# A change to a kernel

A Trainium2 kernel in Tile for eight cores. Each change is traced through the code before it is run; then its result is given, and at the end why.

## The inputs

From the reference program:

~~~python
D_MODEL = 1024
BATCH = 1
SEQ = 256
DEPTH = 2
HEAD_DIM = 64
N_HEADS_A = D_MODEL // (2 * HEAD_DIM)
N_HEADS_B = D_MODEL // (2 * HEAD_DIM)
N_KV_B = max(1, N_HEADS_B // 4)
GROUP_B = N_HEADS_B // N_KV_B
MIX_WIDTH = (N_HEADS_A + N_HEADS_B) * HEAD_DIM
DILATED_CONFIGS = ((128, 1), (512, 4), (2048, 16))
SWA_RADIUS = 128
N_BUCKETS = 32
MAX_DISTANCE = 1024
D_FF = ((8 * D_MODEL // 3 + 127) // 128) * 128
PLE_DIM = 256
EPS = 1e-6
QBLOCK = 128
NEG = -1e30
QKV_WIDTHS = (N_HEADS_A * HEAD_DIM, N_HEADS_A * HEAD_DIM, N_HEADS_A * HEAD_DIM,
              N_HEADS_B * HEAD_DIM, N_KV_B * HEAD_DIM, N_KV_B * HEAD_DIM)
QKV_WIDTH = sum(QKV_WIDTHS)
kernel_name = "hybrid_dilated_swa_macaron_encoder"
_drawn_inputs = setup_float32
def setup_float32(seed: int = 0) -> dict:
    key = jax.random.key(0)
    ks = jax.random.split(key, 20)
    f32 = jnp.float32
    def nrm(k, shape):
        return jax.random.normal(k, shape, f32)
    def w(k, shape, fan_in):
        return nrm(k, shape) * fan_in ** -0.5
    def gain(k, shape):
        return 1.0 + 0.05 * nrm(k, shape)
    return {
        "x": nrm(ks[0], (BATCH, SEQ, D_MODEL)),
        "p": nrm(ks[1], (DEPTH, BATCH, SEQ, PLE_DIM)),
        "rel_bias": 0.5 * nrm(ks[2], (N_BUCKETS, N_HEADS_A + N_HEADS_B)),
        "norm_ffn1": gain(ks[3], (DEPTH, D_MODEL)),
        "ffn1_w_in": w(ks[4], (DEPTH, D_MODEL, 2 * D_FF), D_MODEL),
        "ffn1_w_out": w(ks[5], (DEPTH, D_FF, D_MODEL), D_FF),
        "norm_mix": gain(ks[6], (DEPTH, D_MODEL)),
        "w_qkv": w(ks[7], (DEPTH, D_MODEL, QKV_WIDTH), D_MODEL),
        "q_norm_a": gain(ks[8], (DEPTH, HEAD_DIM)),
        "k_norm_a": gain(ks[9], (DEPTH, HEAD_DIM)),
        "q_norm_b": gain(ks[10], (DEPTH, HEAD_DIM)),
        "k_norm_b": gain(ks[11], (DEPTH, HEAD_DIM)),
        "sink_b": 0.5 * nrm(ks[12], (DEPTH, N_HEADS_B)),
        "w_o": w(ks[13], (DEPTH, MIX_WIDTH, D_MODEL), MIX_WIDTH),
        "norm_ffn2": gain(ks[14], (DEPTH, D_MODEL)),
        "ffn2_w_in": w(ks[15], (DEPTH, D_MODEL, 2 * D_FF), D_MODEL),
        "ffn2_w_out": w(ks[16], (DEPTH, D_FF, D_MODEL), D_FF),
        "norm_ple": gain(ks[17], (DEPTH, D_MODEL)),
        "w_ple_gate": w(ks[18], (DEPTH, D_MODEL, D_MODEL), D_MODEL),
        "w_ple_proj": w(ks[19], (DEPTH, PLE_DIM, D_MODEL), PLE_DIM),
    }
def setup_float32(seed=0):
    import zlib
    import numpy as np
    out = dict(_drawn_inputs(seed))
    spreads = {}
    factors = {'norm_mix': 3.77,
     'q_norm_a': 8.0,
     'k_norm_a': 8.0,
     'q_norm_b': 8.0,
     'k_norm_b': 8.0,
     'sink_b': 8.0,
     'norm_ple': 4.935}
    for name, (base, spread) in spreads.items():
        noise = np.random.default_rng([zlib.crc32(name.encode()), seed]).standard_normal(out[name].shape)
        drawn = base * np.exp(spread * noise) if base else spread * noise
        out[name] = __import__('jax').numpy.asarray(drawn.astype(out[name].dtype))
    for name, factor in factors.items():
        out[name] = (out[name] * factor).astype(out[name].dtype)
    return out
def setup_inputs():
    return {k: jnp.asarray(v).astype(jnp.bfloat16) for k, v in setup_float32(0).items()}
~~~

## The kernel

This version passes the check below. Lines that stand in the diff are not repeated here, as marked.

~~~python
import math
import numpy as np
import concourse.bass as bass
import concourse.tile as tile
from concourse import mybir
F = mybir.ActivationFunctionType
A = mybir.AluOpType
AX = mybir.AxisListType
BF = mybir.dt.bfloat16
F32 = mybir.dt.float32
F16 = mybir.dt.float16
I32 = mybir.dt.int32
U16 = mybir.dt.uint16
# ... lines 14 to 20 stand in the diff
def input_shard_spec():
    return {
        "ffn1_w_out": (None, ALL, None),
        "ffn2_w_out": (None, ALL, None),
        "w_o": (None, None, ALL),
        "w_ple_gate": (None, None, ALL),
        "w_ple_proj": (None, None, ALL),
    }
def _buckets():
    rel = np.arange(512) - 255
    n = np.abs(rel)
    nf = np.maximum(n, 1).astype(np.float32)
    large = 8 + (np.log(nf / np.float32(8)) / np.float32(math.log(128.0)) * np.float32(8)).astype(np.int32)
    large = np.minimum(large, 15)
    b = np.where(rel > 0, 16, 0) + np.where(n < 8, n, large)
    one = np.zeros((32, 512), np.float32)
    one[b, np.arange(512)] = 1.0
    return one
def _masks():
    i = np.arange(256)[:, None]
    j = np.arange(256)[None, :]
    d = np.abs(i - j)
    n = (d <= 64).astype(np.int32) + ((i - j) % 4 == 0) + ((i - j) % 16 == 0)
    a = np.where(n > 0, np.log(np.maximum(n, 1).astype(np.float64)), NEG)
    b = np.where(d <= 128, 0.0, NEG)
# ... lines 46 to 56 stand in the diff
        tp = es.enter_context(tc.sbuf_pool(name="temps", bufs=2))
        ps_gu = es.enter_context(tc.psum_pool(name="ps_gu", bufs=3))
# ... lines 59 to 124 stand in the diff
            kv = spid // 4
# ... lines 126 to 180 stand in the diff
        V.tensor_copy(gains[:], gps[:])
# ... lines 182 to 209 stand in the diff
            return st
        def half_rstd(st):
# ... lines 212 to 229 stand in the diff
            th = tp.tile([P, FF], F32, name="th")
# ... lines 231 to 238 stand in the diff
                T.transpose(tps[0:n, k, :], act[:, k * P : k * P + n], ident16[:])
            actT = tp.tile([P, 3, P], F16, name="actT")
            S.copy(actT[:, 0:2, :], tps[:, 0:2, :])
            V.tensor_copy(actT[0:96, 2, :], tps[0:96, 2, :])
            part = tp.tile([P, 8, P], F16, name="part")
            for q in range(2):
                fo = ps_fo.tile([P, 4, P], F32, name="fo", tag="fo")
                for m in range(4):
                    c = (4 * q + m) * P
                    for k in range(3):
                        n = min(P, FF - k * P)
                        T.matmul(
# ... lines 251 to 330 stand in the diff
            V.tensor_scalar(kT[:, h, :], tps[:, 1, :], kgf[:, l : l + 1], None, op0=A.mult)
# ... lines 332 to 364 stand in the diff
                for a in range(2):
                    T.transpose(tps[:, kt, a, :], p[:, a, kt * P : (kt + 1) * P], ident16[:])
            S.copy(pT[:, 0], tps[:, 0])
            V.tensor_copy(pT[:, 1], tps[:, 1])
# ... lines 369 to 401 stand in the diff
                V.tensor_copy(snkf[:, l : l + 1], snk[:, bass.ds(vpid + 8 * l, 1)])
            scr = nc.dram_tensor("bias_scratch", [2, P, 512], BF)
            for a in range(2):
                tab = tp.tile([32, P], BF, name="tab")
                V.tensor_copy(tab[:], rel[:, bass.ds(vpid + 8 * a, 1)].broadcast_to([32, P]))
                gp = ps_gu.tile([P, 512], F32, name="gp", tag="gu")
# ... lines 408 to 480 stand in the diff
~~~

## The check

Each version is built for the chip and then run in the instruction-level simulator with its race detector on. The run must end, and the outputs must be finite and agree with the reference within bounds. A version can fail by a data race, a semaphore race, a deadlock, NaN or inf, wrong values, a read of memory that it has not written, or a refusal by the build. The simulator fills memory that was never written with NaN and refuses most reads of bytes that still belong to an earlier tile. Tile gives a tile its slot at its first write; tiles of one tag take their slots in the order in which the code first writes them, while other ready work may be reordered; a deadlock over slots is found when the kernel is built. The race detector takes semaphore waits and drains, with what follows from them, as order. Queue order serves between TensorE's matmuls and transposes, except in the row-tile case below; on another engine it does not order a compute instruction's write after an earlier compute instruction's read, whatever the distance. It also counts as data races, when nothing orders them, two engines on one PSUM bank and 32-partition quadrant, reads included; two matmuls from different row tiles of one tiling mode into one bank and quadrant; and two Pool instructions in which different Q7 cores both read or both write the same 16 partitions, the cores being counted from each operand's start partition. A wait on an engine's compute instruction covers its earlier compute instructions. Most reads of SBUF or PSUM bytes last written under another tensor's name are refused, padding included.

## Change 1, to the kernel above

~~~diff
--- before.py
+++ after.py
@@ -14,7 +14,7 @@
 P = 128
 EPS = 1e-6
 NEG = -1e30
-XW = 264
+LW = 136
 FF = 352
 GROUPS = [list(range(8))]
 ALL = ("core_a", "core_b", "hbm")
@@ -46,11 +46,13 @@
     m = np.stack([a, b], axis=1).astype(np.float32)
     return np.ascontiguousarray(m.reshape(2, 128, 2, 256).transpose(1, 0, 2, 3))
 def kernel(tc, ins, outs):
+    import contextlib
+    import ml_dtypes
     nc = tc.nc
     V, S, T, G, SP = nc.vector, nc.scalar, nc.tensor, nc.gpsimd, nc.sync
     spid = SP.partition_id()
     vpid = V.partition_id()
-    import contextlib
+    bf16 = ml_dtypes.bfloat16
     with contextlib.ExitStack() as es:
         cp = es.enter_context(tc.sbuf_pool(name="const", bufs=1))
         wp = es.enter_context(tc.sbuf_pool(name="weights", bufs=1))
@@ -59,66 +61,55 @@
         ps_fo = es.enter_context(tc.psum_pool(name="ps_fo", bufs=2))
         ps_tr = es.enter_context(tc.psum_pool(name="ps_tr", bufs=1))
         ps_sm = es.enter_context(tc.psum_pool(name="ps_sm", bufs=2))
-        every = []
+        KINDS = ["a1", "hi", "lo", "ao", "x2", "a2", "xp", "xo"]
+        every = {}
         for l in range(2):
-            for st in range(7):
-                wide = st == 1
-                dt = U16 if wide else BF if (l == 1 and st == 6) else F16
+            for kd in KINDS:
+                dt = {"hi": BF, "lo": U16}.get(kd, F16)
+                if l == 1 and kd == "xo":
+                    dt = BF
                 for h in range(2):
-                    every.append(cp.tile([P, 8, XW if wide else P], dt, name=f"every{l}{st}{h}"))
+                    every[l, kd, h] = cp.tile([P, 8, LW if kd == "lo" else P], dt, name=f"every_{kd}{l}{h}")
+        slots = {key: i for i, key in enumerate(every)}
         cc = es.enter_context(
-            tc.collective(replica_groups=GROUPS, shared_outs=[e[:] for e in every], sems=28)
+            tc.collective(replica_groups=GROUPS, shared_outs=[e[:] for e in every.values()], sems=len(every))
         )
-        count = [0]
-        def gather(msg):
-            i = count[0]
-            count[0] += 1
-            inc = cc.remote_dma_broadcast_einops(
-                every[i][:], msg[:], remote_sem=cc.sems[i], repeat="R p f -> S p R f"
-            )
-            cc.wait_inc(cc.sems[i], inc, acquire=[every[i][:]])
-            return every[i]
-        def alltoall(src):
-            i = count[0]
-            count[0] += 1
-            inc = cc.remote_dma_broadcast_einops(
-                every[i][:], src[:], remote_sem=cc.sems[i], rearrange="R p S f -> S p R f"
-            )
-            cc.wait_inc(cc.sems[i], inc, acquire=[every[i][:]])
-            return every[i]
-        xr = cp.tile([P, 2, 1024], BF, name="xr")
-        for h in range(2):
-            SP.dma_start(out=xr[:, h, :], in_=ins["x"][0, h * P : (h + 1) * P, :])
-        nrm = cp.tile([64, P], BF, name="nrm")
-        for n, key in enumerate(["norm_ffn1", "norm_mix", "norm_ffn2", "norm_ple"]):
-            S.dma_start(
-                out=nrm[16 * n : 16 * (n + 1), :], in_=ins[key][:, :].rearrange("l (k p) -> (l k) p", p=P)
-            )
-        rel = cp.tile([32, 16], BF, name="rel")
-        S.dma_start(out=rel[:], in_=ins["rel_bias"][:, :])
-        import ml_dtypes
-        onehot_d = nc.inline_tensor(_buckets().astype(ml_dtypes.bfloat16), name="onehot_const")
-        mask_d = nc.inline_tensor(_masks(), name="mask_const")
-        ident_d = nc.inline_tensor(np.eye(128, dtype=np.float32).astype(ml_dtypes.bfloat16), name="ident_const")
-        identf_d = nc.inline_tensor(np.eye(128, dtype=np.float32), name="identf_const")
-        ident = cp.tile([P, P], BF, name="ident")
-        S.dma_start(out=ident[:], in_=ident_d[:, :])
+        def exchange(key, src, **pattern):
+            dst, sem = every[key], cc.sems[slots[key]]
+            inc = cc.remote_dma_broadcast_einops(dst[:], src[:], remote_sem=sem, **pattern)
+            cc.wait_inc(sem, inc, acquire=[dst[:]])
+            return dst
+        def gather(l, kd, h, msg):
+            return exchange((l, kd, h), msg, repeat="R p f -> S p R f")
+        def alltoall(l, kd, h, src):
+            return exchange((l, kd, h), src, rearrange="R p S f -> S p R f")
+        es.enter_context(tc.manual_schedule())
+        pending = []
+        SYNC = mybir.DependencyInfo(mybir.DependencyClass.Sync, mybir.DependencyReason.DATA)
+        def later(out, src):
+            pending.append((out, src))
+        def pace(n, after=None):
+            for _ in range(min(n, len(pending))):
+                out, src = pending.pop(0)
+                d = SP.dma_start(out=out, in_=src)
+                if after is not None:
+                    tc.add_manual_dep(d.ins, after.ins.name, SYNC, reason="pace the loads")
         W = {}
         def load_in(l, f):
             w = W["in", l, f] = wp.tile([P, 8, 2 * FF], BF, name=f"win{l}{f}", tag="win", bufs=3)
             src = ins[f"ffn{f}_w_in"][l].rearrange("(k p) c -> p k c", p=P)
             for k in range(0, 8, 2):
                 for g in range(2):
-                    SP.dma_start(
-                        out=w[:, k : k + 2, g * FF : (g + 1) * FF],
-                        in_=src[:, k : k + 2, bass.ds(spid * FF + g * 2816, FF)],
+                    later(
+                        w[:, k : k + 2, g * FF : (g + 1) * FF],
+                        src[:, k : k + 2, bass.ds(spid * FF + g * 2816, FF)],
                     )
         def load_out(l, f):
             w = W["out", l, f] = wp.tile([P, 3, 1024], BF, name=f"wout{l}{f}", tag="wout", bufs=3)
             src = ins[f"ffn{f}_w_out"][l]
             for k in range(3):
                 n = min(P, FF - k * P)
-                SP.dma_start(out=w[0:n, k, :], in_=src[k * P : k * P + n, :])
+                later(w[0:n, k, :], src[k * P : k * P + n, :])
         def load_qkv(l):
             w = W["qkv", l] = wp.tile([P, 8, 384], BF, name=f"wqkv{l}")
             src = ins["w_qkv"][l].rearrange("(k p) c -> p k c", p=P)
@@ -126,55 +117,81 @@
             for j, at in enumerate(
                 [spid * 64, spid * 64 + 1536, spid * 64 + 512, kv * 64 + 2048, spid * 64 + 1024, kv * 64 + 2176]
             ):
-                SP.dma_start(out=w[:, :, j * 64 : (j + 1) * 64], in_=src[:, :, bass.ds(at, 64)])
+                later(w[:, :, j * 64 : (j + 1) * 64], src[:, :, bass.ds(at, 64)])
         def load_o(l):
             w = W["o", l] = wp.tile([P, 8, P], BF, name=f"wo{l}")
             for a in range(2):
-                SP.dma_start(
-                    out=w[64 * a : 64 * (a + 1), :, :],
-                    in_=ins["w_o"][l, 512 * a : 512 * (a + 1)].rearrange("(k p) c -> p k c", p=64),
+                later(
+                    w[64 * a : 64 * (a + 1), :, :],
+                    ins["w_o"][l, 512 * a : 512 * (a + 1)].rearrange("(k p) c -> p k c", p=64),
                 )
-        def load_ple(l):
+        def load_gate(l):
             w = W["gate", l] = wp.tile([P, 8, P], BF, name=f"wgate{l}")
-            SP.dma_start(out=w[:], in_=ins["w_ple_gate"][l].rearrange("(k p) c -> p k c", p=P))
-        load_in(0, 1)
-        load_out(0, 1)
+            src = ins["w_ple_gate"][l].rearrange("(k p) c -> p k c", p=P)
+            for k in range(0, 8, 4):
+                later(w[:, k : k + 4, :], src[:, k : k + 4, :])
+        def load_pp(l):
+            later(pr[:, l], ins["p"][l, 0].rearrange("(t p) c -> p t c", p=P))
+            later(wproj[:, l], ins["w_ple_proj"][l].rearrange("(k p) c -> p k c", p=P))
+        onehot_d = nc.inline_tensor(_buckets().astype(bf16), name="onehot_const")
+        mask_d = nc.inline_tensor(_masks(), name="mask_const")
+        ident_d = nc.inline_tensor(np.eye(128, dtype=np.float32).astype(bf16), name="ident_const")
+        identf_d = nc.inline_tensor(np.eye(128, dtype=np.float32), name="identf_const")
+        ident = cp.tile([P, P], BF, name="ident")
+        nrm = cp.tile([64, P], BF, name="nrm")
+        rel = cp.tile([32, 16], BF, name="rel")
         onehot = cp.tile([32, 512], BF, name="onehot")
-        S.dma_start(out=onehot[:], in_=onehot_d[:, :])
         qg = cp.tile([P, 2], BF, name="qg")
         kg = cp.tile([P, 2], BF, name="kg")
+        snk = cp.tile([P, 16], BF, name="snk")
+        identf = cp.tile([P, P], F32, name="identf")
+        pr = cp.tile([P, 2, 2, 256], BF, name="pr")
+        wproj = cp.tile([P, 2, 2, P], BF, name="wproj")
+        bias = cp.tile([P, 2, 2, 256], F32, name="bias")
+        S.dma_start(out=ident[:], in_=ident_d[:, :])
+        for n, key in enumerate(["norm_ffn1", "norm_mix", "norm_ffn2", "norm_ple"]):
+            S.dma_start(
+                out=nrm[16 * n : 16 * (n + 1), :], in_=ins[key][:, :].rearrange("l (k p) -> (l k) p", p=P)
+            )
+        xr = cp.tile([P, 2, 1024], BF, name="xr")
+        SP.dma_start(out=xr[:, 0, :], in_=ins["x"][0, 0:P, :])
+        load_in(0, 1)
+        pace(2)
+        SP.dma_start(out=xr[:, 1, :], in_=ins["x"][0, P : 2 * P, :])
+        load_out(0, 1)
+        load_qkv(0)
+        pace(len(pending))
+        S.dma_start(out=rel[:], in_=ins["rel_bias"][:, :])
+        S.dma_start(out=onehot[:], in_=onehot_d[:, :])
+        S.dma_start(out=identf[:], in_=identf_d[:, :])
         for t, nm in ((qg, "q_norm"), (kg, "k_norm")):
             for a, s in enumerate("ab"):
                 S.dma_start(out=t[64 * a : 64 * (a + 1), :], in_=ins[f"{nm}_{s}"][:, :].rearrange("l e -> e l"))
-        snk = cp.tile([P, 16], BF, name="snk")
         S.dma_start(out=snk[:], in_=ins["sink_b"][:, :].flatten().unsqueeze(0).broadcast_to([P, 16]))
-        load_qkv(0)
+        for t in range(2):
+            later(bias[:, t], mask_d[:, t])
         load_o(0)
-        mask = cp.tile([P, 2, 2, 256], F32, name="mask")
-        S.dma_start(out=mask[:], in_=mask_d[:, :, :, :])
-        identf = cp.tile([P, P], F32, name="identf")
-        S.dma_start(out=identf[:], in_=identf_d[:, :])
         load_in(0, 2)
         load_out(0, 2)
-        load_ple(0)
-        pr = cp.tile([P, 2, 2, 256], BF, name="pr")
-        wproj = cp.tile([P, 2, 2, P], BF, name="wproj")
-        for l in range(2):
-            SP.dma_start(out=pr[:, l], in_=ins["p"][l, 0].rearrange("(t p) c -> p t c", p=P))
-            SP.dma_start(out=wproj[:, l], in_=ins["w_ple_proj"][l].rearrange("(k p) c -> p k c", p=P))
+        load_gate(0)
+        load_pp(0)
         load_in(1, 1)
         load_out(1, 1)
         load_qkv(1)
         load_o(1)
         load_in(1, 2)
         load_out(1, 2)
-        load_ple(1)
+        load_gate(1)
+        load_pp(1)
         ones = cp.tile([P, 1], BF, name="ones")
         V.memset(ones[:], 1.0)
+        mhalf = cp.tile([P, 4], F32, name="mhalf")
+        V.memset(mhalf[:], -0.5)
+        qT = cp.tile([P, 2, 2, P], F32, name="qT")
+        V.memset(qT[:], 0.0)
+        kT = cp.tile([P, 2, P], F32, name="kT")
         ident16 = cp.tile([P, P], F16, name="ident16")
         V.tensor_copy(ident16[:], ident[:])
-        mhalf = cp.tile([P, 1], F32, name="mhalf")
-        V.memset(mhalf[:], -0.5)
         gps = ps_tr.tile([P, 64], BF, name="gps", tag="tr")
         T.transpose(gps[:], nrm[:], ident[0:64, 0:64])
         gains = cp.tile([P, 64], F32, name="gains")
@@ -182,28 +199,25 @@
         mygain = cp.tile([P, 2], F32, name="mygain")
         for l in range(2):
             V.tensor_copy(mygain[:, l : l + 1], gains[:, bass.ds(vpid + 16 + 8 * l, 1)])
-        def prescale(w, n, l):
-            for k in range(8):
+        def prescale(w, n, l, ks=range(8)):
+            for k in ks:
                 c = 16 * n + 8 * l + k
                 V.tensor_scalar(w[:, k, :].bitcast(F16), w[:, k, :], gains[:, c : c + 1], None, op0=A.mult)
         resid = [tp.tile([P, P], F32, name="resid", bufs=4) for h in range(2)]
-        xT = []
-        for h in range(2):
-            t = cp.tile([P, 8, P], BF, name=f"xT{h}")
+        xT = [cp.tile([P, 8, P], BF, name=f"xT{h}") for h in range(2)]
+        def load_x(h):
             for q in range(2):
-                xps = ps_gu.tile([P, 4, P], BF, name="xps", tag="gu")
+                xps = ps_fo.tile([P, 4, P], BF, name="xps", tag="fo")
                 for k in range(4):
                     c = 4 * q + k
                     T.transpose(xps[:, k, :], xr[:, h, c * P : (c + 1) * P], ident[:])
-                if q == 0:
-                    S.copy(t[:, 0:4, :], xps[:])
-                else:
-                    V.tensor_copy(t[:, 4:8, :], xps[:])
-            V.tensor_copy(resid[h][:], t[:, bass.ds(vpid, 1), :].squeeze(1))
-            xT.append(t)
-        def mean_square(xT):
+                S.copy(xT[h][:, 4 * q : 4 * q + 4, :], xps[:])
+            V.tensor_copy(resid[h][:], xT[h][:, bass.ds(vpid, 1), :].squeeze(1))
+        def squares(xT):
             sq = tp.tile([P, 8, P], BF, name="sq")
             V.tensor_tensor(sq[:], xT[:], xT[:], op=A.mult)
+            return sq
+        def row_sums(sq):
             st = ps_sm.tile([P, 1], F32, name="st", tag="sm")
             for k in range(8):
                 T.matmul(st[:], lhsT=sq[:, k, :], rhs=ones[:], start=(k == 0), stop=(k == 7))
@@ -212,18 +226,21 @@
             v4 = tp.tile([P, 1], F32, name="v4")
             V.tensor_scalar(v4[:], st[:], 4.0 / 1024, 4 * EPS, op0=A.mult, op1=A.add)
             rh = tp.tile([P, 1], F32, name="rh")
-            G.tensor_tensor(rh[:], v4[:], mhalf[:], op=A.pow)
+            G.tensor_tensor(rh[:], v4[:], mhalf[:, 0:1], op=A.pow)
             return v4, rh
-        def ffn_partial(l, f, xT):
-            w, wo = W["in", l, f], W["out", l, f]
-            st = mean_square(xT)
+        def ffn_in(l, f, xT):
+            w = W["in", l, f]
+            sq = squares(xT)
             g = ps_gu.tile([P, FF], F32, name="g", tag="gu")
             u = ps_gu.tile([P, FF], F32, name="u", tag="gu")
-            for c, o in ((0, g), (1, u)):
+            def mm(c, o):
                 for k in range(8):
                     T.matmul(
-                        o[:], lhsT=xT[:, k, :], rhs=w[:, k, c * FF : (c + 1) * FF].bitcast(F16), start=(k == 0), stop=(k == 7)
+                        o[:], lhsT=xT[:, k, :], rhs=w[:, k, c * FF : (c + 1) * FF].bitcast(F16),
+                        start=(k == 0), stop=(k == 7),
                     )
+            mm(0, g)
+            st = row_sums(sq)
             v4, rh = half_rstd(st)
             rq = tp.tile([P, 1], F32, name="rq")
             V.reciprocal(rq[:], v4[:])
@@ -231,8 +248,12 @@
             S.activation(th[:], g[:], F.Tanh, scale=rh[:])
             a = tp.tile([P, FF], F32, name="a")
             V.scalar_tensor_tensor(a[:], th[:], 1.0, g[:], op0=A.add, op1=A.mult)
+            mm(1, u)
             act = tp.tile([P, FF], F16, name="act")
             V.scalar_tensor_tensor(act[:], a[:], rq[:], u[:], op0=A.mult, op1=A.mult)
+            return act
+        def ffn_out(l, f, act):
+            wo = W["out", l, f]
             tps = ps_tr.tile([P, 3, P], F16, name="tps", tag="tr")
             for k in range(3):
                 n = min(P, FF - k * P)
@@ -251,80 +272,78 @@
                             fo[:, m, :], lhsT=wo[0:n, k, c : c + P], rhs=actT[0:n, k, :], start=(k == 0), stop=(k == 2)
                         )
                 if q == 0:
-                    V.tensor_copy(part[:, 0:4, :], fo[:])
+                    S.copy(part[:, 0:4, :], fo[:])
                 else:
-                    S.copy(part[:, 4:8, :], fo[:])
-            return part
-        def update(h, delta, name):
-            msg = cp.tile([P, P], F16, name=f"msg_{name}{h}")
-            V.tensor_tensor(msg[:], delta[:], resid[h][:], op=A.add)
-            new = tp.tile([P, P], F32, name="resid", bufs=4)
-            V.tensor_tensor(new[:], delta[:], resid[h][:], op=A.add)
-            resid[h] = new
-            return msg
-        def update_wide(h, delta, l):
-            new = tp.tile([P, P], F32, name="resid", bufs=4)
-            V.tensor_tensor(new[:], delta[:], resid[h][:], op=A.add)
-            resid[h] = new
-            msg = cp.tile([P, XW], U16, name=f"msg_mix{l}{h}")
-            sq = tp.tile([P, P], BF, name="sqo", bufs=1)
-            S.activation(sq[:], new[:], F.Square)
-            y = tp.tile([P, P], F32, name="y")
-            V.tensor_scalar(y[:], new[:], mygain[:, l : l + 1], None, op0=A.mult)
-            V.tensor_copy(msg[:, 0:P].bitcast(BF), y[:])
-            V.tensor_tensor(msg[:, P : 2 * P].bitcast(BF), y[:], msg[:, 0:P].bitcast(BF), op=A.subtract)
-            st = ps_sm.tile([P, 1], F32, name="sto", tag="sm")
-            T.matmul(st[:], lhsT=sq[:], rhs=ones[:], start=True, stop=True)
-            nc.any.memset(msg[:, 258:XW], 0)
-            S.copy(msg[:, 256:258].bitcast(F32), st[:])
-            return msg
+                    S.copy(part[:, 4:6, :], fo[:, 0:2, :])
+                    last = V.tensor_copy(part[:, 6:8, :], fo[:, 2:4, :])
+            return part, last
         def summed(parts):
             s = ps_sm.tile([P, P], F32, name="s", tag="sm")
             for r in range(8):
                 T.matmul(s[:], lhsT=ident16[:], rhs=parts[:, r, :], start=(r == 0), stop=(r == 7))
             return s
-        def rsqrt(v, n):
-            y = tp.tile([P, n], F32, name="rs_y")
-            sh = tp.tile([P, n], I32, name="rs_sh")
-            V.tensor_scalar(sh[:], v[:].bitcast(I32), 1, None, op0=A.arith_shift_right)
-            V.tensor_scalar(y[:].bitcast(I32), sh[:], -1.0, float(0x5F3759DF), op0=A.mult, op1=A.add)
-            for i in range(2):
-                b = tp.tile([P, n], F32, name=f"rs_b{i}")
-                V.tensor_tensor(b[:], y[:], y[:], op=A.mult)
-                V.scalar_tensor_tensor(b[:], b[:], -0.5, v[:], op0=A.mult, op1=A.mult)
-                y2 = tp.tile([P, n], F32, name=f"rs_y{i}")
-                V.scalar_tensor_tensor(y2[:], b[:], 1.5, y[:], op0=A.add, op1=A.mult)
-                y = y2
-            return y
-        def qkv(l, h, xT, kT, qT, vv):
+        def new_resid(h, delta):
+            new = tp.tile([P, P], F32, name="resid", bufs=4)
+            V.tensor_tensor(new[:], delta[:], resid[h][:], op=A.add)
+            resid[h] = new
+            return new
+        def update(l, kd, h, delta, n=2):
+            msg = tp.tile([P, P], F16, name="msg", bufs=4)
+            last = V.tensor_tensor(msg[:], delta[:], resid[h][:], op=A.add)
+            out = gather(l, kd, h, msg)
+            new_resid(h, delta)
+            pace(n, last)
+            return out
+        def update_mix(l, h, delta, n=2):
+            new = new_resid(h, delta)
+            g = mygain[:, l : l + 1]
+            sq = tp.tile([P, P], BF, name="sqo")
+            S.activation(sq[:], new[:], F.Square)
+            hi = tp.tile([P, P], BF, name="hi")
+            V.tensor_scalar(hi[:], new[:], g, None, op0=A.mult)
+            xh = gather(l, "hi", h, hi)
+            lo = tp.tile([P, LW], U16, name="lo")
+            nc.vector.memset(lo[:, P + 2 : LW], 0)
+            V.scalar_tensor_tensor(lo[:, 0:P].bitcast(BF), new[:], g, hi[:], op0=A.mult, op1=A.subtract)
+            st = ps_sm.tile([P, 1], F32, name="sto", tag="sm")
+            T.matmul(st[:], lhsT=sq[:], rhs=ones[:], start=True, stop=True)
+            last = S.copy(lo[:, P : P + 2].bitcast(F32), st[:])
+            xl = gather(l, "lo", h, lo)
+            pace(n, last)
+            return xh, xl
+        def qkv_in(l, h, xh, xl):
             w = W["qkv", l]
             o = ps_gu.tile([P, 384], F32, name="o", tag="gu")
-            for k in range(8):
-                for j in range(2):
-                    T.matmul(
-                        o[:], lhsT=xT[:, k, j * P : (j + 1) * P].bitcast(BF), rhs=w[:, k, :],
-                        start=(k == 0 and j == 0), stop=(k == 7 and j == 1),
-                    )
+            for j, x in enumerate((xh, xl)):
+                for k in range(8):
+                    lhsT = x[:, k, 0:P] if j == 0 else x[:, k, 0:P].bitcast(BF)
+                    T.matmul(o[:], lhsT=lhsT, rhs=w[:, k, :], start=(k == 0 and j == 0), stop=(k == 7 and j == 1))
             st = tp.tile([P, 1], F32, name="stm")
-            V.tensor_reduce(st[:], xT[:, :, 256:258].bitcast(F32).rearrange("p r o -> p o r"), axis=AX.X, op=A.add)
-            v5 = tp.tile([P, 5], F32, name="v5")
-            V.tensor_scalar(v5[:, 4:5], st[:], 1.0 / 1024, EPS, op0=A.mult, op1=A.add)
+            V.tensor_reduce(st[:], xl[:, :, P : P + 2].bitcast(F32).rearrange("p r o -> p o r"), axis=AX.X, op=A.add)
+            vx = tp.tile([P, 1], F32, name="vx")
+            V.tensor_scalar(vx[:], st[:], 1.0 / 1024, EPS, op0=A.mult, op1=A.add)
             ve = tp.tile([P, 1], F32, name="ve")
-            V.tensor_scalar(ve[:], v5[:, 4:5], EPS, None, op0=A.mult)
+            V.tensor_scalar(ve[:], vx[:], EPS, None, op0=A.mult)
+            rx = tp.tile([P, 1], F32, name="rx")
+            G.tensor_tensor(rx[:], vx[:], mhalf[:, 0:1], op=A.pow)
             sq4 = tp.tile([P, 4, 64], F32, name="sq4")
             S.activation(sq4[:], o[:, 0:256], F.Square)
             ss = tp.tile([P, 4], F32, name="ss")
             V.tensor_reduce(ss[:], sq4[:], axis=AX.X, op=A.add)
-            V.tensor_scalar(v5[:, 0:4], ss[:], 1.0 / 64, ve[:], op0=A.mult, op1=A.add)
-            rs = rsqrt(v5, 5)
+            v5 = tp.tile([P, 4], F32, name="v5")
+            V.tensor_scalar(v5[:], ss[:], 1.0 / 64, ve[:], op0=A.mult, op1=A.add)
+            rs = tp.tile([P, 4], F32, name="rs")
+            G.tensor_tensor(rs[:], v5[:], mhalf[:], op=A.pow)
+            S.activation(vv[:, h, :], o[:, 256:384], F.Copy, scale=rx[:])
             qk = tp.tile([P, 4, 64], F32, name="qk")
             V.tensor_tensor(
                 qk[:],
                 o[:, 0:256].rearrange("p (a e) -> p a e", a=4),
-                rs[:, 0:4].unsqueeze(2).broadcast_to([P, 4, 64]),
+                rs[:].unsqueeze(2).broadcast_to([P, 4, 64]),
                 op=A.mult,
             )
-            S.activation(vv[:, h, :], o[:, 256:384], F.Copy, scale=rs[:, 4:5])
+            return qk
+        def qk_transpose(l, h, qk):
             tps = ps_tr.tile([P, 2, P], F32, name="qkt", tag="tr")
             for j in range(2):
                 T.transpose(tps[:, j, :], qk[:, 2 * j : 2 * j + 2, :], identf[:])
@@ -332,33 +351,38 @@
             for a in range(2):
                 r = slice(64 * a, 64 * (a + 1))
                 S.activation(qT[r, h, a, :], tps[r, 0, :], F.Copy, scale=qgf[r, l : l + 1])
-        def attend(l, h, kT, qT, vv):
+        def scores(h):
             s = ps_gu.tile([P, 2, 256], F32, name="s", tag="gu")
             for a in range(2):
                 T.matmul(s[:, a, :], lhsT=qT[:, h, a, :], rhs=kT[:], start=True, stop=True)
+            return s
+        def softmax(l, h, s):
             lg = tp.tile([P, 2, 256], F32, name="lg")
             m = tp.tile([P, 2], F32, name="m")
+            nm = tp.tile([P, 2], F32, name="nm")
+            p = tp.tile([P, 2, 256], F16, name="p")
+            den = tp.tile([P, 2], F32, name="den")
             for a in range(2):
                 V.tensor_tensor_reduce(
                     out=lg[:, a, :], in0=s[:, a, :], in1=bias[:, h, a, :], scale=1.0, scalar=NEG,
                     op0=A.add, op1=A.max, accum_out=m[:, a : a + 1],
                 )
-            nm = tp.tile([P, 2], F32, name="nm")
             V.tensor_scalar(nm[:, 0:1], m[:, 0:1], -1.0, None, op0=A.mult)
             V.tensor_scalar(nm[:, 1:2], m[:, 1:2], snkf[:, l : l + 1], -1.0, op0=A.max, op1=A.mult)
-            p = tp.tile([P, 2, 256], F16, name="p")
-            den = tp.tile([P, 2], F32, name="den")
             for a in range(2):
                 S.activation(
                     p[:, a, :], lg[:, a, :], F.Exp, bias=nm[:, a : a + 1], accum_out=den[:, a : a + 1]
                 )
             es_ = tp.tile([P, 1], F32, name="es")
             S.activation(es_[:], nm[:, 1:2], F.Exp, bias=snkf[:, l : l + 1])
+            return p, den, es_
+        def normalize(p, den, es_):
             V.tensor_tensor(den[:, 1:2], den[:, 1:2], es_[:], op=A.add)
             rd = tp.tile([P, 2], F32, name="rd")
             V.reciprocal(rd[:], den[:])
             for a in range(2):
                 V.tensor_scalar(p[:, a, :], p[:, a, :], rd[:, a : a + 1], None, op0=A.mult)
+        def attend(l, h, p):
             tps = ps_tr.tile([P, 2, 2, P], F16, name="pt", tag="tr")
             pT = tp.tile([P, 2, 2, P], F16, name="pT")
             for kt in range(2):
@@ -369,33 +393,35 @@
             o = ps_sm.tile([P, 2, P], F32, name="oT", tag="sm")
             for kt in range(2):
                 T.matmul(o[:], lhsT=vv[:, kt, :], rhs=pT[:, kt], start=(kt == 0), stop=(kt == 1))
-            msg = cp.tile([P, P], F16, name=f"msg_ao{l}{h}")
-            V.tensor_copy(msg[0:64, :], o[0:64, 0, :])
+            msg = tp.tile([P, P], F16, name="msg", bufs=4)
             S.copy(msg[64:128, :], o[64:128, 1, :])
-            return msg
-        def proj(l, h, oT):
+            last = V.tensor_copy(msg[0:64, :], o[0:64, 0, :])
+            out = gather(l, "ao", h, msg)
+            pace(2, last)
+            return out
+        def proj(l, oT):
             w = W["o", l]
             s = ps_sm.tile([P, P], F32, name="wo", tag="sm")
             for r in range(8):
                 T.matmul(s[:], lhsT=w[:, r, :], rhs=oT[:, r, :], start=(r == 0), stop=(r == 7))
-            return update(h, s, f"o{l}")
-        def ple_delta(l, h, xT):
+            return s
+        def ple_gate(l, xT):
             w = W["gate", l]
-            st = mean_square(xT)
-            v4, rh = half_rstd(st)
+            sq = squares(xT)
+            st = row_sums(sq)
             gt = ps_sm.tile([P, P], F32, name="gt", tag="sm")
             for k in range(8):
                 T.matmul(gt[:], lhsT=xT[:, k, :], rhs=w[:, k, :].bitcast(F16), start=(k == 0), stop=(k == 7))
+            v4, rh = half_rstd(st)
             th = tp.tile([P, P], F32, name="pth")
             S.activation(th[:], gt[:], F.Tanh, scale=rh[:])
-            return th, pph[l][h]
-        prescale(W["in", 0, 1], 0, 0)
-        bias = mask
+            return th
         qgf = cp.tile([P, 2], F32, name="qgf")
         kgf = cp.tile([P, 2], F32, name="kgf")
         snkf = cp.tile([P, 2], F32, name="snkf")
         pph = [[cp.tile([P, P], F32, name=f"pph{l}{h}") for h in range(2)] for l in range(2)]
-        def make_bias():
+        tbs = []
+        def make_tables():
             V.tensor_scalar(qgf[:], qg[:], 0.125, None, op0=A.mult)
             V.tensor_copy(kgf[:], kg[:])
             for l in range(2):
@@ -408,73 +434,94 @@
                 T.matmul(gp[:], lhsT=tab[:], rhs=onehot[:], start=True, stop=True)
                 gs = tp.tile([P, 512], BF, name="gs")
                 S.copy(gs[:], gp[:])
-                S.dma_start(out=scr[a], in_=gs[:])
+                SP.dma_start(out=scr[a], in_=gs[:])
+            for a in range(2):
                 tb = tp.tile([P, 2, 256], BF, name="tb")
                 for t in range(2):
                     src = scr[a]
                     skew = bass.AP(src.tensor, a * P * 512 + 255 - 128 * t, [[511, P], [1, 256]])
-                    S.dma_start(out=tb[:, t, :], in_=skew)
-                V.tensor_tensor(bias[:, :, a, :], tb[:], mask[:, :, a, :], op=A.add)
-        def make_pp():
-            for l in range(2):
-                pT = tp.tile([P, 2, 256], BF, name="plT", bufs=1)
-                tps = ps_tr.tile([P, 2, 256], BF, name="ptp", tag="tr")
+                    SP.dma_start(out=tb[:, t, :], in_=skew)
+                tbs.append(tb)
+        def make_bias():
+            for a in range(2):
+                V.tensor_tensor(bias[:, :, a, :], bias[:, :, a, :], tbs[a][:], op=A.add)
+        def make_pp(l):
+            pT = tp.tile([P, 2, 256], BF, name="plT", bufs=1)
+            tps = ps_tr.tile([P, 2, 256], BF, name="ptp", tag="tr")
+            for k in range(2):
+                for t in range(2):
+                    T.transpose(tps[:, k, t * P : (t + 1) * P], pr[:, l, t, k * P : (k + 1) * P], ident[:])
+            S.copy(pT[:], tps[:])
+            for t in range(2):
+                o = ps_sm.tile([P, P], F32, name="ppo", tag="sm")
                 for k in range(2):
-                    for t in range(2):
-                        T.transpose(tps[:, k, t * P : (t + 1) * P], pr[:, l, t, k * P : (k + 1) * P], ident[:])
-                S.copy(pT[:], tps[:])
-                for t in range(2):
-                    o = ps_sm.tile([P, P], F32, name="ppo", tag="sm")
-                    for k in range(2):
-                        T.matmul(
-                            o[:], lhsT=pT[:, k, t * P : (t + 1) * P], rhs=wproj[:, l, k, :], start=(k == 0), stop=(k == 1)
-                        )
-                    V.tensor_scalar(pph[l][t][:], o[:], 0.5, None, op0=A.mult)
+                    T.matmul(
+                        o[:], lhsT=pT[:, k, t * P : (t + 1) * P], rhs=wproj[:, l, k, :], start=(k == 0), stop=(k == 1)
+                    )
+                V.tensor_scalar(pph[l][t][:], o[:], 0.5, None, op0=A.mult)
+        H = range(2)
+        load_x(0)
+        load_x(1)
+        make_tables()
+        prescale(W["in", 0, 1], 0, 0)
         cur = xT
         for l in range(2):
-            kT = cp.tile([P, 2, P], F32, name=f"kT{l}", tag="kT")
-            qT = cp.tile([P, 2, 2, P], F32, name=f"qT{l}", tag="qT")
-            vv = cp.tile([P, 2, P], F16, name=f"vv{l}", tag="vv")
-            G.memset(qT[:], 0.0)
-            parts = [None, None]
-            for h in range(2):
-                parts[h] = alltoall(ffn_partial(l, 1, cur[h]))
+            vv = cp.tile([P, 2, P], F16, name=f"vv{l}")
+            acts = [ffn_in(l, 1, cur[h]) for h in H]
+            parts = []
+            for h in H:
+                part, last = ffn_out(l, 1, acts[h])
+                parts.append(alltoall(l, "a1", h, part))
+                pace(2, last)
             if l == 0:
                 make_bias()
-            nxt = [gather(update_wide(h, summed(parts[h]), l)) for h in range(2)]
-            for h in range(2):
-                qkv(l, h, nxt[h], kT, qT, vv)
-            oT = [gather(attend(l, h, kT, qT, vv)) for h in range(2)]
+            xs = [update_mix(l, h, summed(parts[h])) for h in H]
+            qk = [qkv_in(l, h, *xs[h]) for h in H]
+            for h in H:
+                qk_transpose(l, h, qk[h])
+            sc = [scores(h) for h in H]
+            sm = [softmax(l, h, sc[h]) for h in H]
+            oT = []
+            for h in H:
+                normalize(*sm[h])
+                oT.append(attend(l, h, sm[h][0]))
             prescale(W["in", l, 2], 2, l)
-            nxt = [gather(proj(l, h, oT[h])) for h in range(2)]
-            for h in range(2):
-                parts[h] = alltoall(ffn_partial(l, 2, nxt[h]))
+            cur = [update(l, "x2", h, proj(l, oT[h])) for h in H]
+            acts = [ffn_in(l, 2, cur[h]) for h in H]
+            parts = []
+            for h in H:
+                part, last = ffn_out(l, 2, acts[h])
+                parts.append(alltoall(l, "a2", h, part))
+                pace(2, last)
             prescale(W["gate", l], 3, l)
-            if l == 0:
-                make_pp()
-            nxt = [gather(update(h, summed(parts[h]), f"f2{l}")) for h in range(2)]
+            make_pp(l)
+            cur = [update(l, "xp", h, summed(parts[h])) for h in H]
             if l == 0:
                 prescale(W["in", 1, 1], 0, 1)
+                ths = [ple_gate(l, cur[h]) for h in H]
                 cur = []
-                for h in range(2):
-                    th, pp = ple_delta(l, h, nxt[h])
+                for h in H:
                     dl = tp.tile([P, P], F16, name="dl")
-                    V.scalar_tensor_tensor(dl[:], th[:], 1.0, pp[:], op0=A.add, op1=A.mult)
+                    V.scalar_tensor_tensor(dl[:], ths[h][:], 1.0, pph[l][h][:], op0=A.add, op1=A.mult)
                     dT = ps_sm.tile([P, P], F32, name="dT", tag="sm")
                     T.matmul(dT[:], lhsT=dl[:], rhs=ident16[:], start=True, stop=True)
-                    cur.append(gather(update(h, dT, f"p{l}")))
+                    cur.append(update(l, "xo", h, dT))
             else:
-                for h in range(2):
-                    xrow = ps_sm.tile([P, P], F32, name="xrow", tag="sm")
+                base = []
+                for h in H:
+                    xrow = ps_tr.tile([P, P], F32, name="xrow", tag="tr")
                     T.transpose(xrow[:], resid[h][:], identf[:])
-                    base = tp.tile([P, P], F32, name="base")
-                    V.tensor_tensor(base[:], xrow[:], pph[l][h][:], op=A.add)
-                    th, pp = ple_delta(l, h, nxt[h])
+                    b = tp.tile([P, P], F32, name="base")
+                    V.tensor_tensor(b[:], xrow[:], pph[l][h][:], op=A.add)
+                    base.append(b)
+                ths = [ple_gate(l, cur[h]) for h in H]
+                for h in H:
                     dl = tp.tile([P, P], F32, name="dlf")
-                    V.tensor_tensor(dl[:], th[:], pp[:], op=A.mult)
-                    msg = cp.tile([P, P], BF, name=f"msg_out{h}")
-                    V.tensor_tensor(msg[:], dl[:], base[:], op=A.add)
-                    full = gather(msg)
+                    V.tensor_tensor(dl[:], ths[h][:], pph[l][h][:], op=A.mult)
+                    msg = tp.tile([P, P], BF, name="msgo")
+                    V.tensor_tensor(msg[:], dl[:], base[h][:], op=A.add)
+                    full = gather(l, "xo", h, msg)
                     SP.dma_start(
                         out=outs[0][0, h * P : (h + 1) * P, :], in_=full[:].rearrange("p r f -> p (r f)")
                     )
+        pace(len(pending))
~~~

### Trace

1. The hunks, in order.
- Constants: `XW` becomes `LW = 136`.
- Shared outputs: 28 tiles become 32 in a dict `every`; `sems=len(every)`; `exchange` picks tile and semaphore by key.
- Scheduling: `tc.manual_schedule()` is entered. Loads go to a list `pending` through `later`, and `pace(n, after)` issues the next n on SP.
- Loads: `load_in`, `load_out`, `load_qkv`, `load_o`, `load_gate`, `load_pp` all queue; the mask is now loaded into `bias`.
- Setup: `mhalf` is `[P, 4]`; `qT` is a single zeroed tile; `xps` moves to tag `fo`.
- FFN: split into `ffn_in` and `ffn_out`, with `part` evacuated by ScalarE and VectorE.
- Mix message: split into `hi` (BF) and `lo` (U16, 136 wide); `rsqrt` becomes a Pool `pow`.
- Attention, projection and gate are split; the bias tables are split into `make_tables` and `make_bias`.
- Main loop: reordered, with `pace` calls inside; `xrow` moves to tag `tr`.

2. Shared space. Before: 24 tiles of 8·128·2 = 2048 bytes and 4 of 8·264·2 = 4224, which is 66048. After: 28 of 2048 and 4 of 8·136·2 = 2176, which is 66048 as well. Semaphores are 32, one per key, each used by one exchange, so no wait can be met by another key's increments. PSUM pools are 3 + 2 + 1 + 2 = 8 banks, with no pool changed.

3. `lo`: who writes the 136 columns? 0..127 by `scalar_tensor_tensor`, 128..129 by `S.copy(lo[:, P : P + 2].bitcast(F32), st[:])`, 130..135 by the memset. All are written before `gather(l, "lo", h, lo)`. The readers take `[:, k, 0:P]` and `P : P + 2`, at byte 256, a multiple of 4. Closed.

4. Pool `pow` with `mhalf[:]`: `[P, 4]` against `v5` `[P, 4]`, all in SBUF, no PSUM operand. The GPSIMD bar on PSUM is respected. `st` for `half_rstd` is scaled by VectorE into `v4` first.

5. `ps_gu` with three slots: `ffn_in` takes g0, u0 for h = 0, then g1 and u1 for h = 1. u1 needs g0's slot, whose last reader is `V.scalar_tensor_tensor(a[:], th[:], 1.0, g[:], ...)`, before u1 in code order and dependent on nothing of h = 1. No cycle. Scores use two slots after both `o` tiles are consumed.

6. Initial loads. `load_in(0, 1)` queues 8, `pace(2)` issues two; `load_out(0, 1)` and `load_qkv(0)` follow, and `pace(len(pending))` empties the list. So `prescale(W["in", 0, 1], 0, 0)` reads a full tile. Closed.

7. The second fill of `pending`, counted from the loops:
- `bias` halves: 0, 1.
- `load_o(0)`: 2, 3.
- `load_in(0, 2)` (k = 0, 2, 4, 6 times g = 0, 1): 4 to 11.
- `load_out(0, 2)`: 12 to 14.
- `load_gate(0)` (`range(0, 8, 4)`): 15, 16.
- `load_pp(0)`: 17, 18.
- `load_in(1, 1)`: 19 to 26.
- `load_out(1, 1)`: 27 to 29; `load_qkv(1)`: 30 to 35, and so on to 52.

8. Is each load issued before the first read of its tile? The trip l = 0:
- Two `pace(2, last)` after `ffn_out(0, 1)` issue 0 to 3. `make_bias` reads `bias`: written.
- Two `update_mix`, default n=2, issue 4 to 7.
- Two `attend`, each `pace(2, last)`, issue 8 to 11. `prescale(W["in", l, 2], 2, l)` needs 4 to 11: exactly complete.
- `proj` reads `W["o", 0]`, loads 2 and 3: issued. The two `update(l, "x2", ...)` issue 12 to 15.
- `ffn_out(0, 2)` needs 12 to 14: issued. Its two paces issue 16 to 19.
- `prescale(W["gate", l], 3, l)` needs 15, 16, and `make_pp(0)` needs 17, 18: issued.
- The two `update(l, "xp", ...)` issue 20 to 23.
- Next comes `prescale(W["in", 1, 1], 0, 1)`, needing 19 to 26.

9. Are 24 to 26 issued anywhere before that prescale? Six stages of two calls with two loads each make 24, which is indices 0 to 23. No other `pace` stands between; the next is inside `update(l, "xo", h, dT)`, after the prescale. So three loads are missing: index 24 is k = 4, 5 with g = 1; 25 and 26 are k = 6, 7 with both halves.

10. What does the prescale read? `V.tensor_scalar(w[:, k, :].bitcast(F16), w[:, k, :], gains[:, c : c + 1], ...)` for k = 4 to 7 takes all 704 columns. For k = 4, 5 columns 352 to 703 are unwritten; for k = 6, 7 all are. Could another write fill them? The tile has tag `win` with `bufs=3` and is third after `win01` and `win02`, so it has a fresh slot and no earlier tile's data. Could the scheduler pull the later DMAs ahead? They follow in the trace, so their relation to this read is write after read, not a source for it. The manual schedule keeps them after.

11. What follows: the in-place prescale reads never-written bytes, and the DMAs 24 to 26, issued in the `xo` updates, then overwrite its output with raw bf16, which `ffn_in(1, 1)` would read as F16. The read comes first.

12. Remaining places, briefly. `pace` waits on `last`, an instruction already in program order, so SP cannot wait on something behind its own queued loads there. `wout` tail rows 96 to 127 of k = 2 stay unread since `n = 96`. `xrow` under tag `tr` is read by `base` before the next allocation needs the slot.

13. Weighing: the missing loads are fixed by the count in the code and are met on every schedule. NaN and wrong weights are consequences of the same read. The forecast is a read of memory never written, at the prescale of layer 1's first input weight.

Verdict before the run: it reads memory that it has not written, or goes out of bounds (chance of passing: 4 in 100).

### Result

The version read memory that it had not written, or went out of bounds.

~~~text
concourse.bass_interp.WorkerFailure: Worker process crashed during simulation: 3 (exit code 1), 4 (exit code 1), 5 (exit code 1), 6 (exit code 1), 8 (exit code 1)
Worker 3 raised RuntimeError: Attempt to read data for sbuf tensor win11_207 (id: 57) accessed memory that's partially uninitialized
(The other workers' errors are in this exception's `raised`, and on stderr.)
~~~

## Trying a fix

Steps 9 and 10 found it: `win11_207` is that prescale's tile, missing loads 24 to 26. The same slip follows: even after three extra loads, layer 1 prescales `W["in", 1, 2]` (38 to 45) with only 0 to 42 issued. Both `xp` and `xo` therefore need larger paces.

~~~diff
--- before.py
+++ after.py
@@ -496,5 +496,5 @@
             prescale(W["gate", l], 3, l)
             make_pp(l)
-            cur = [update(l, "xp", h, summed(parts[h])) for h in H]
+            cur = [update(l, "xp", h, summed(parts[h]), n=4) for h in H]
             if l == 0:
                 prescale(W["in", 1, 1], 0, 1)
@@ -506,5 +506,5 @@
                     dT = ps_sm.tile([P, P], F32, name="dT", tag="sm")
                     T.matmul(dT[:], lhsT=dl[:], rhs=ident16[:], start=True, stop=True)
-                    cur.append(update(l, "xo", h, dT))
+                    cur.append(update(l, "xo", h, dT, n=4))
             else:
                 base = []
~~~

The `xp` calls now issue 20 to 27, covering 26, and `xo` issues 28 to 35. In layer 1, `ffn_out`, `update_mix` and `attend` reach 39, 43 and 47, past 45; `x2` reaches 51 and the next pace 52, before gate and projection reads. `win12` reuses the slot of `win01`, read last in layer 0's first FFN, so no cycle appears. No tile or semaphore is added. A race or value fault hidden behind the crash remains the main risk. Chance of passing: 77 in 100.

The patched version passed the check.

The run confirms that the two larger paces remove the uninitialized read and that no later reader lacks a load; it was not run on a chip. The patch cures the fault. By count, "Both `xp` and `xo` therefore need larger paces" is too strong: five loads a call at `xp` alone reach 29, and `attend` in layer 1 then reaches 45 exactly. It gives up only part of the pacing at these two stages. The count shows no further place to mend.

## Why change 1 failed

The deciding rule comes from the code: `later` only records a load, and none exists in the program until `pace` pops it. A read traced before that pop therefore has no write to wait for. In the earlier kernel `load_in` called `SP.dma_start` directly in setup, before the loop. A chip would be harmed too (not run): the prescale would use stale bytes, and the late DMAs would then put raw bf16 where `ffn_in` reads F16.

The trace in hindsight. The forecast was right, and steps 7 to 9 decided it; their counts hold. Step 10 does not need its sentence "The manual schedule keeps them after": the write-after-read relation that it names already keeps the late DMAs behind the read. Step 8 traced only the first layer, so the later shortfalls of the failing version were not counted: 28 and 29 for `wout11`, 40 to 45 for `win12`, 46 to 48 for `wout12`, 49 and 50 for the second gate and 51 and 52 for `make_pp(1)`; the patched version has none of them. The passing run settles in the simulator the doubts closed in steps 2 to 6 and 12, whose lines the patch leaves alone.

To carry over. When eager loads become a queue drained by counted calls, number the queue entries and, for each reader, compare the last entry that writes bytes it reads with the loads popped before it, in every layer and not only the first. Other parts of the tile may come later, as `pr[:, 1]` does after `make_pp(0)` has read `pr[:, 0]`.
